# A change to a kernel

A Trainium2 kernel in Tile. Each change is traced through the code before it is run; then its result is given, and at the end why.

## The inputs

From the reference program:

~~~python
D_MODEL = 1024
BATCH = 1
SEQ = 1024
DEPTH = 1
CHUNK = 64
LEFT_CHUNKS = 8
BAND = (LEFT_CHUNKS + 1) * CHUNK
ATT_HEADS = 8
ATT_HEAD_DIM = 64
ATT_WIDTH = ATT_HEADS * ATT_HEAD_DIM
MAX_REL_DIST = 128
SGU_CHUNK = 128
SGU_GROUPS = 4
SGU_WIDTH = 512
SGU_GROUP_DIM = SGU_WIDTH // SGU_GROUPS
N_BRANCHES = 2
IN_WIDTH = 3 * ATT_WIDTH + 2 * SGU_WIDTH + N_BRANCHES * D_MODEL
D_FF = -(-(8 * D_MODEL) // (3 * 256)) * 256
EPS = 1e-6
kernel_name = "hybrid_chunk_attn_sgu_block"
_first_inputs = setup_inputs
_narrow_inputs = setup_inputs
~~~

The reference program's inputs, by name, type and shape:

~~~text
x: float32 [1, 1024, 1024]
norm_mix: float32 [1, 1024]
w_in: float32 [1, 1024, 4608]
att_rel_bias: float32 [1, 8, 257]
sgu_norm_gain: float32 [1, 512]
sgu_norm_bias: float32 [1, 512]
sgu_w: float32 [1, 4, 128, 128]
sgu_b: float32 [1, 4, 128]
w_br_att: float32 [1, 512, 1024]
w_br_sgu: float32 [1, 512, 1024]
b_gate: float32 [1, 2, 1024]
w_out: float32 [1, 1024, 1024]
norm_ffn: float32 [1, 1024]
w_ffn_in: float32 [1, 1024, 5632]
w_ffn_out: float32 [1, 2816, 1024]
norm_final: float32 [1024]
~~~

## The kernel

This version passes the check below. Parts that the changes do not touch are left out, as marked.

~~~python
from contextlib import ExitStack
import numpy as np
import concourse.bass as bass
import concourse.tile as tile
from concourse import mybir
from concourse._compat import with_exitstack
from concourse.masks import make_identity
F32 = mybir.dt.float32
F32R = mybir.dt.float32r
AF = mybir.ActivationFunctionType
OP = mybir.AluOpType
P = 128
D = 1024
S = 1024
KB = D // P
HALF = 512
NT = S // P
HEADS = 8
DH = 64
PAIRS = HEADS // 2
BANDT = 5
GROUPS = 4
DFF = 2816
FB = DFF // P
PARTS = 3
LAST = FB - 6 * PARTS
EPS = 1e-6
NEG = -1e30
GELU_A = 0.044715
GELU_C = 0.7978845608028654
@with_exitstack
def encoder_block(ctx: ExitStack, tc: tile.TileContext, xT, w_in, w_v, w_vs, w_att, w_sgu, w_out,
                  w_ffn_in, w_ffn_out, rel, sgu_wT, sgu_rows, sgu_b, vecs, out):
    nc = tc.nc
    PSUM = bass.MemoryType.PSUM
    const = ctx.enter_context(tc.tile_pool(name="const", bufs=1))
    slots = ctx.enter_context(tc.tile_pool(name="slots", bufs=36))
    wpool = ctx.enter_context(tc.tile_pool(name="wpool", bufs=2))
    tmps = ctx.enter_context(tc.tile_pool(name="tmps", bufs=5))
    small = ctx.enter_context(tc.tile_pool(name="small", bufs=4))
    dram = ctx.enter_context(tc.tile_pool(name="dram", bufs=1, space=bass.MemoryType.DRAM))
    mixer = ctx.enter_context(ExitStack())
    more = mixer.enter_context(tc.tile_pool(name="more", bufs=3))
    ps_d = ctx.enter_context(tc.tile_pool(name="ps_d", bufs=3, space=PSUM))
    banks = ctx.enter_context(ExitStack())
    ps_w = banks.enter_context(tc.tile_pool(name="ps_w", bufs=1, space=PSUM))
    ctx.enter_context(tc.manual_schedule())
    def slot(name, shape=(P, S), dt=F32, pool=slots):
        return pool.tile(list(shape), dt, name=name, tag="slot")
    def tmp(name, shape=(P, HALF), dt=F32):
        return tmps.tile(list(shape), dt, name=name, tag="tmp")
    psum = {"wide": ps_w, "dense": [ps_d], "n": 0}
    def dense_ps(name):
        pools = psum["dense"]
        psum["n"] += 1
        return pools[psum["n"] % len(pools)].tile([P, HALF], F32, name=name, tag="dense")
    def wide_ps(name, tag, shape=(P, S)):
        if psum["wide"] is None:
            return dense_ps(name)
        return psum["wide"].tile(list(shape), F32, name=name, tag=tag)
    units = []
    def block(name, src, cols, keep=None):
        units.append(dict(name=name, src=src, cols=cols, keep=keep))
        return units[-1]
    state = {"dma": 0, "split": 0}
    def two_slots(name, pool=slots):
        return [slot(f"{name}_{part}", dt=F32R, pool=pool) for part in ("hi", "lo")]
    def hi_lo_slot(name):
        t = slot(name, (P, 2, HALF), F32R)
        return t[:, 0], t[:, 1]
    def weight_parts(name, pool=wpool):
        return [pool.tile([P, D], F32R, name=f"{name}_{part}", tag=part) for part in ("hi", "lo")]
    def dma_to(n):
        while state["dma"] < min(n, len(units)):
            u = units[state["dma"]]
            u["raw"] = wpool.tile([P, u["cols"]], F32, name=u["name"] + "_raw", tag="raw")
            nc.sync.dma_start(u["raw"], u["src"])
            state["dma"] += 1
    def split_to(n):
        while state["split"] < min(n, len(units)):
            u = units[state["split"]]
            dma_to(state["split"] + 1)
            u["hi"], u["lo"] = (u["keep"] or weight_parts)(u["name"])
            u["hi"], u["lo"] = u["hi"][:, :u["cols"]], u["lo"][:, :u["cols"]]
            nc.scalar.copy(u["hi"], u["raw"])
            nc.gpsimd.tensor_tensor(out=u["lo"], in0=u["raw"], in1=u["hi"].bitcast(F32), op=OP.subtract)
            state["split"] += 1
    def begin(u):
        n = units.index(u)
        split_to(n + 1)
        dma_to(n + 3)
        split_to(n + 2)
    def split(dst, src, lo_engine=None):
        hi, lo = dst
        nc.scalar.copy(hi, src)
        (lo_engine or nc.gpsimd).tensor_tensor(out=lo, in0=src, in1=hi.bitcast(F32), op=OP.subtract)
    def passes(u, k, rhs):
        hi, lo = rhs
        wh, wl = u["hi"][:, k * P:(k + 1) * P], u["lo"][:, k * P:(k + 1) * P]
        return ((wh, hi), (wh, lo), (wl, hi))
    def half_unit(u, rhs, s, ps):
        kc = len(rhs)
        for k in range(kc):
            for i, (w, x) in enumerate(passes(u, k, rhs[k])):
                nc.tensor.matmul(ps, w, x[:, s], start=k == 0 and i == 0, stop=k == kc - 1 and i == 2)
                yield
    pending = []
    def late_ops(keep, n=None):
        while len(pending) > keep and n != 0:
            if next(pending[0], 0) == 0:
                pending.pop(0)
            elif n is not None:
                n -= 1
    def dense(u, rhs, evac):
        begin(u)
        for half in range(2):
            ps = dense_ps(f"{u['name']}_{half}")
            s = slice(half * HALF, (half + 1) * HALF)
            late_ops(1)
            yield from half_unit(u, rhs, s, ps)
            ops = evac(half, s, ps)
            if ops is not None:
                pending.append(ops)
    def drain(*gens):
        for g in gens:
            for _ in g:
                pass
    qw, kw, uw = {}, {}, {}
    for j in range(PAIRS):
        qw[j] = block(f"wq{j}", w_in[j], D)
        kw[j] = block(f"wk{j}", w_in[4 + j], D)
        if j == 0:
            vw = [block(f"wv{i}", w_v[i], D, keep=two_slots) for i in range(4)]
    for g in range(GROUPS):
        uw[g] = block(f"wu{g}", w_in[8 + g], D)
    gw = {}
    bw = {}
    for b, wb in enumerate((w_att, w_sgu)):
        for j in range(KB):
            gw[b, j] = block(f"wg{b}_{j}", w_in[12 + 8 * b + j], D)
            bw[b, j] = block(f"wb{b}_{j}", wb[j], HALF)
            if b == 0 and j == 1:
                vsw = [block(f"wvs{i}", w_vs[i], D, keep=lambda n, i=i: two_slots(n, late if i < 3 else more)) for i in range(4)]
    ow = [[block(f"wo{half}_{j}", w_out[j], D) for j in range(KB)] for half in range(2)]
    vec = const.tile([P, 40], F32, name="vec")
    nc.scalar.dma_start(vec, vecs)
    g_mix, g_ffn, g_fin, b_gate = vec[:, 0:8], vec[:, 8:16], vec[:, 16:24], vec[:, 24:40]
    ident = const.tile([P, P], F32, name="ident")
    make_identity(nc, ident)
    ones = const.tile([P, 1], F32, name="ones")
    nc.gpsimd.memset(ones, 1.0)
    minus_half = const.tile([P, NT], F32, name="minus_half")
    nc.gpsimd.memset(minus_half, -0.5)
    def inverse_rms(name, ss, n):
        a = small.tile([P, n], F32, name=name + "_a", tag="rms_a")
        y = small.tile([P, n], F32, name=name + "_y", tag="rms_y")
        t = small.tile([P, n], F32, name=name + "_t", tag="rms_t")
        nc.vector.tensor_scalar(a, ss, 1.0 / D, EPS, op0=OP.mult, op1=OP.add)
        return newton(y, a, t)
    def newton(y, a, t):
        nc.gpsimd.tensor_tensor(out=y, in0=a, in1=minus_half[:, :a.shape[1]], op=OP.pow)
        nc.vector.scalar_tensor_tensor(t, y, -0.5, y, op0=OP.mult, op1=OP.mult)
        nc.vector.tensor_tensor(out=t, in0=t, in1=a, op=OP.mult)
        nc.vector.scalar_tensor_tensor(y, t, 1.5, y, op0=OP.add, op1=OP.mult)
        return y
    def sum_features(name, acc, n, tag="v"):
        ps = wide_ps(name, tag, (P, HALF if tag == "v" else S))
        for i in range(n):
            nc.tensor.matmul(ps[:, i:i + 1], acc[:, i * P:(i + 1) * P], ones, start=True, stop=True)
        return ps[:, :n]
    def spread(cols, ps, n):
        for i in range(n):
            nc.tensor.transpose(ps[:, i * P:(i + 1) * P], cols[:, i:i + 1].to_broadcast([P, P]), ident)
    xg = []
    acc = slot("acc")
    def load_x(k):
        xk = slot(f"x{k}")
        nc.sync.dma_start(xk, xT[k * P:(k + 1) * P, :])
        hi, lo = slot(f"xh{k}", dt=F32R), slot(f"xl{k}", dt=F32R)
        xg.append((hi, lo))
        nc.scalar.activation(hi, xk, AF.Copy, scale=g_mix[:, k:k + 1])
        return xk
    def square_x(k, xk):
        hi, lo = xg[k]
        nc.vector.scalar_tensor_tensor(lo, xk, g_mix[:, k:k + 1], hi.bitcast(F32), op0=OP.mult, op1=OP.subtract)
        q = acc if k == 0 else slot(f"xq{k}")
        nc.scalar.activation(q, xk, AF.Square)
        if k:
            nc.vector.tensor_tensor(out=acc, in0=acc, in1=q, op=OP.add)
    def load_first(u, c0, c1):
        s = slice(c0, c1)
        if c0 == 0:
            for part in ("raw", "hi", "lo"):
                u[part] = wpool.tile([P, D], F32 if part == "raw" else F32R, name=u["name"] + part, tag=part)
        nc.sync.dma_start(u["raw"][:, s], u["src"][:, s])
        nc.scalar.copy(u["hi"][:, s], u["raw"][:, s])
        nc.gpsimd.tensor_tensor(out=u["lo"][:, s], in0=u["raw"][:, s], in1=u["hi"][:, s].bitcast(F32), op=OP.subtract)
    warm = small.tile([P, 1], F32, name="warm", tag="warm", bufs=1)
    nc.scalar.activation(warm, ones, AF.Square)
# ... lines 200 to 208 left out
    for k in range(2, KB):
        square_x(k, load_x(k))
        if k >= 6:
            split_to(k - 3)
    dma_to(6)
    split_to(6)
    first = [dense_ps("q0a"), dense_ps("q0b"), dense_ps("k0a"), wide_ps("k0b", "v", (P, HALF))]
    for k in range(KB):
        for i, u in enumerate((qw[0], kw[0])):
            for n, (w, x) in enumerate(passes(u, k, xg[k])):
                for half in range(2):
                    nc.tensor.matmul(first[2 * i + half], w, x[:, half * HALF:(half + 1) * HALF],
                                     start=k == 0 and n == 0, stop=k == KB - 1 and n == 2)
    ss = sum_features("ss1", acc, NT, "t")
    def project(ps, pieces, t):
        for k in range(KB):
            u, i = pieces[k // 2], k % 2
            wh, wl = (u[part][:, i * HALF:(i + 1) * HALF] for part in ("hi", "lo"))
            hi, lo = (x[:, t * P:(t + 1) * P] for x in xg[k])
            for n, (a, b) in enumerate(((hi, wh), (hi, wl), (lo, wh))):
                nc.tensor.matmul(ps, a, b, start=k == 0 and n == 0, stop=k == KB - 1 and n == 2)
                yield
    dma_to(6)
    split_to(6)
    v = [(slot(f"vh{i}", (P, 2, HALF), F32R), slot(f"vl{i}", (P, 2, HALF), F32R)) for i in range(NT // 2)]
    rstd = slot("rstd")
    rstd_tok = const.tile([P, NT], F32, name="rstd_tok")
    def head_operands(j):
        return {n: slot(f"{n}{j}", dt=F32R) for n in ("qa", "qb", "ka", "kb", "kl")}
    def q_evac(o):
        def evac(half, s, ps):
            t = tmp("qt")
            nc.vector.scalar_tensor_tensor(t, ps, DH ** -0.5, rstd[:, s], op0=OP.mult, op1=OP.mult)
            yield 1
            nc.scalar.copy(o["qa"][:DH, s], t[:DH])
            yield 1
            nc.scalar.copy(o["qb"][DH:, s], t[DH:])
            yield 1
            nc.gpsimd.tensor_tensor(out=o["qa"][DH:, s], in0=t[:DH], in1=o["qa"][:DH, s].bitcast(F32), op=OP.subtract)
            nc.gpsimd.tensor_tensor(out=o["qb"][:DH, s], in0=t[DH:], in1=o["qb"][DH:, s].bitcast(F32), op=OP.subtract)
        return evac
    def k_evac(o):
        def evac(half, s, ps):
            t = tmp("kt")
            nc.vector.tensor_tensor(out=t, in0=ps, in1=rstd[:, s], op=OP.mult)
            yield 1
            nc.scalar.copy(o["ka"][:DH, s], t[:DH])
            yield 1
            nc.scalar.copy(o["kb"][DH:, s], t[DH:])
            yield 1
            nc.vector.tensor_copy(o["ka"][DH:, s], o["ka"][:DH, s].bitcast(F32))
            yield 1
            nc.vector.tensor_copy(o["kb"][:DH, s], o["kb"][DH:, s].bitcast(F32))
            yield 1
            for n, r in (("ka", slice(0, DH)), ("kb", slice(DH, P))):
                nc.gpsimd.tensor_tensor(out=o["kl"][r, s], in0=t[r], in1=o[n][r, s].bitcast(F32), op=OP.subtract)
        return evac
    nc.vector.tensor_copy(rstd_tok, inverse_rms("rms1", ss, NT))
    qk = {0: head_operands(0)}
    for i in range(NT // 2):
        ps = wide_ps(f"v{i}", "st"[i % 2], (P, 2, HALF))
        for n in range(2):
            drain(project(ps[:, n], vw, 2 * i + n))
            if i == 0 and n == 0:
                ps2 = wide_ps("rstd1", "t")
                spread(rstd_tok, ps2, NT)
                nc.scalar.copy(rstd, ps2)
        if i:
            dma_to(6 + i)
            split_to(5 + i)
        if i == 0:
            for evac, tiles in ((q_evac(qk[0]), first[:2]), (k_evac(qk[0]), first[2:])):
                for half in range(2):
                    drain(evac(half, slice(half * HALF, (half + 1) * HALF), tiles[half]))
        for n in range(2):
            t = 2 * i + n
            hi, lo = (x[:, n] for x in v[i])
            nc.scalar.activation(hi, ps[:, n], AF.Copy, scale=rstd_tok[:, t:t + 1])
            nc.vector.scalar_tensor_tensor(lo, ps[:, n], rstd_tok[:, t:t + 1], hi.bitcast(F32),
                                           op0=OP.mult, op1=OP.subtract)
    att = [slot(f"att{j}", pool=more if j else slots) for j in range(PAIRS)]
    biases = {}
    band = BANDT * P
    def load_bias(h):
        b = apool.tile([P, band], F32, name=f"bias{h}", tag="bias", bufs=4)
        nc.sync.dma_start(b[:, 3 * P:], rel[h])
        nc.gpsimd.tensor_copy(b[:, :3 * P], b[:, 3 * P:3 * P + 1].to_broadcast([P, 3 * P]))
        nc.gpsimd.memset(b[DH:, :64], NEG)
        nc.gpsimd.memset(b[:DH, band - 64:], NEG)
        biases[h] = b
    steps = [(2 * j + n, (t + 4 * n) % NT) for j in range(PAIRS) for t in range(NT) for n in range(2)]
    live = {}
    def scores(i):
        h, t = steps[i]
        nb = min(t + 1, BANDT)
        w = nb * P
        k0 = (t + 1) * P - w
        o = qk[h // 2]
        q, k, r = ((o["qa"], o["ka"], slice(0, DH)), (o["qb"], o["kb"], slice(DH, P)))[h % 2]
        parts = 2 if nb == BANDT else 1
        c = w // parts
        ps = wide_ps(f"s{i}", "s", (P, 2, HALF))
        qs = slice(t * P, (t + 1) * P)
        for a in range(parts):
            ks = slice(k0 + a * c, k0 + (a + 1) * c)
            nc.tensor.matmul(ps[:, a, :c], q[:, qs], k[:, ks], start=True, stop=False)
            nc.tensor.matmul(ps[:, a, :c], q[r, qs], o["kl"][r, ks], start=False, stop=True)
        p = apool.tile([P, band], F32, name=f"p{i}", tag="p")
        low, tot, inv = (small.tile([P, 1], F32, name=f"{n}{i}", tag=n) for n in ("low", "tot", "inv"))
        bias = biases[h][:, band - w:]
        nc.vector.tensor_tensor_reduce(
            out=p[:, :w].rearrange("p (a c) -> p a c", a=parts), in0=ps[:, :parts, :c],
            in1=bias.rearrange("p (a c) -> p a c", a=parts), scale=-1.0, scalar=3e38,
            op0=OP.add, op1=OP.min, accum_out=low)
        live[i] = dict(p=p[:, :w], low=low, tot=tot, inv=inv, nb=nb)
    def exponents(i):
        e = live[i]
        nc.scalar.activation(e["p"], e["p"], AF.Exp, bias=e["low"], scale=-1.0, accum_out=e["tot"])
        nc.vector.reciprocal(e["inv"], e["tot"])
        nc.vector.tensor_scalar(e["p"], e["p"], e["inv"], None, op0=OP.mult)
    def turn(i):
        e = live[i]
        ps = wide_ps(f"t{i}", "t")
        for b in range(e["nb"]):
            nc.tensor.transpose(ps[:, b * P:(b + 1) * P], e["p"][:, b * P:(b + 1) * P], ident)
        w = e["nb"] * P
        hi, lo = (apool.tile([P, band], F32R, name=f"pt{n}{i}", tag=f"pt{n}") for n in "hl")
        nc.scalar.copy(hi[:, :w], ps[:, :w])
        nc.vector.tensor_tensor(out=lo[:, :w], in0=ps[:, :w], in1=hi[:, :w].bitcast(F32), op=OP.subtract)
        e["pt"] = (hi, lo)
    def values(i):
        h, t = steps[i]
        e = live.pop(i)
        hi, lo = e["pt"]
        ps = wide_ps(f"o{i}", "v", (P, HALF))[:DH, :P]
        nb = e["nb"]
        for b in range(nb):
            kt = t - nb + 1 + b
            vh, vl = (x[:, kt % 2, h * DH:(h + 1) * DH] for x in v[kt // 2])
            bs = slice(b * P, (b + 1) * P)
            for n, (x, y) in enumerate(((vh, hi), (vh, lo), (vl, hi))):
                nc.tensor.matmul(ps, x, y[:, bs], start=b == 0 and n == 0, stop=b == nb - 1 and n == 2)
        r = slice((h % 2) * DH, (h % 2) * DH + DH)
        nc.vector.tensor_copy(att[h // 2][r, t * P:(t + 1) * P], ps)
    def project_pair(j):
        qk[j] = head_operands(j)
        yield from dense(qw[j], xg, q_evac(qk[j]))
        yield from dense(kw[j], xg, k_evac(qk[j]))
    def gelu_ops(x):
        a = tmp("gelu")
        def cubic():
            nc.scalar.activation(a, x, AF.Square)
            yield 1
            nc.vector.tensor_scalar(a, a, GELU_A, 1.0, op0=OP.mult, op1=OP.add)
            yield 1
            nc.gpsimd.tensor_tensor(out=a, in0=a, in1=x, op=OP.mult)
            yield 1
        def rest(dst):
            nc.scalar.activation(a, a, AF.Tanh, scale=GELU_C)
            yield 1
            nc.vector.scalar_tensor_tensor(dst, a, 1.0, x, op0=OP.add, op1=OP.mult)
            yield 1
        return cubic, rest
    gu = []
    def project_u(g):
        gu.append(slot(f"gu{g}"))
        def evac(half, s, ps):
            x = tmp("ux")
            nc.vector.tensor_tensor(out=x, in0=ps, in1=rstd[:, s], op=OP.mult)
            yield 1
            cubic, rest = gelu_ops(x)
            yield from cubic()
            yield from rest(gu[g][:, s])
        yield from dense(uw[g], xg, evac)
    def take(gen, n):
        for _ in range(n):
            if next(gen, 0) == 0:
                return
    with tc.tile_pool(name="apool", bufs=2) as apool:
        load_bias(0)
        load_bias(1)
        filler = iter(())
        for i in range(len(steps) + 2):
            if i % (2 * NT) == 0 and i < len(steps):
                drain(filler)
                late_ops(0)
                j = i // (2 * NT) + 1
                filler = project_pair(j) if j < PAIRS else (x for g in range(GROUPS) for x in project_u(g))
            share = 8 if i < 2 or i >= len(steps) else 3 if j < PAIRS else 5
            if i < len(steps):
                if i % NT == 4 and j < PAIRS:
                    load_bias(2 * j + i // NT % 2)
                scores(i)
            take(filler, share)
            late_ops(0, 1)
            if 1 <= i <= len(steps):
                turn(i - 1)
            if i < len(steps):
                exponents(i)
            take(filler, share)
            late_ops(0, 1 if j < PAIRS else 2)
            if i >= 2:
                values(i - 2)
        drain(filler)
        late_ops(0)
    late = mixer.enter_context(tc.tile_pool(name="late", bufs=6))
    vh = []
    rows = slot("rows", (P, 2, HALF))
    nc.sync.dma_start(rows, sgu_rows.partition_broadcast(P))
    mix = slot("mix", (P, 2, GROUPS, P), pool=more)
    nc.sync.dma_start(mix[:, 0], sgu_wT)
    nc.sync.dma_start(mix[:, 1], sgu_b.partition_broadcast(P))
    for g in range(GROUPS):
        nc.gpsimd.affine_select(out=mix[:, 0, g], in_=mix[:, 0, g], pattern=[[1, P]], compare_op=OP.is_ge,
                                fill=0.0, base=0, channel_multiplier=-1)
    def gate_values():
        split_to(units.index(vsw[-1]) + 1)
        vh.extend(slot(f"vs{i}", (P, 2, HALF)) for i in range(NT // 2))
        agg = small.tile([P, NT, 2], F32, name="agg", tag="agg", bufs=1)
        scale = small.tile([P, NT], F32, name="lnr", tag="lnr", bufs=1)
        rest = {}
        def gelu_end(t):
            y = vh[t // 2][:, t % 2]
            drain(rest.pop(t)(y))
            stats = small.tile([P, 6], F32, name=f"stats{t}", tag="stats")
            nc.vector.bn_stats(stats, y)
            nc.vector.bn_aggr(agg[:, t], stats)
        def deviations(t0, n):
            a, s = (small.tile([P, n], F32, name=f"ln{x}{t0}", tag=f"ln{x}") for x in "as")
            r = scale[:, t0:t0 + n]
            nc.vector.tensor_scalar(a, agg[:, t0:t0 + n, 1], 0.25, EPS, op0=OP.mult, op1=OP.add)
            newton(r, a, s)
            nc.vector.tensor_scalar(r, r, 0.5, None, op0=OP.mult)
        def normalize(t):
            y = vh[t // 2][:, t % 2]
            nc.vector.scalar_tensor_tensor(y, y, agg[:, t, 0:1], rows[:, 0], op0=OP.subtract, op1=OP.mult)
            nc.vector.scalar_tensor_tensor(y, y, scale[:, t:t + 1], rows[:, 1], op0=OP.mult, op1=OP.add)
        for t in range(NT):
            ps = dense_ps(f"vs{t}")
            drain(project(ps, vsw, t))
            x = tmp("vsx")
            nc.scalar.activation(x, ps, AF.Copy, scale=rstd_tok[:, t:t + 1])
            cubic, rest[t] = gelu_ops(x)
            drain(cubic())
            if t:
                gelu_end(t - 1)
            if t == 4:
                deviations(0, 4)
            if t > 4:
                normalize(t - 5)
                after = units.index(vsw[-1]) + 1
                dma_to(after + t - 4)
                split_to(after + t - 5)
        normalize(3)
        yield 1
        gelu_end(NT - 1)
        yield 1
        deviations(4, 4)
        yield 1
        for t in range(4, NT):
            normalize(t)
            yield 1
    sgu = []
    def mix_positions(g):
        pair = two_slots(f"sgu{g}", late if g < 3 else more)
        sgu.append(pair)
        mp = wide_ps(f"mix{g}", "st"[g % 2], (P, NT, P))
        for t in range(NT):
            nc.tensor.matmul(mp[:, t], vh[t // 2][:, t % 2, g * P:(g + 1) * P], mix[:, 0, g], start=True, stop=True)
        for half in range(2):
            s = slice(half * HALF, (half + 1) * HALF)
            m = tmp("mixed")
            nc.vector.tensor_tensor(out=m.rearrange("p (n t) -> p n t", n=4), in0=mp[:, 4 * half:4 * half + 4],
                                    in1=mix[:, 1, g][:, None, :].to_broadcast([P, 4, P]), op=OP.add)
            nc.vector.scalar_tensor_tensor(m, m, 0.5, gu[g][:, s], op0=OP.mult, op1=OP.mult)
            split([d[:, s] for d in pair], m)
    attT = []
    for j in range(PAIRS):
        attT.append(two_slots(f"attT{j}"))
        split(attT[j], att[j], nc.vector)
    m0, merged = [], ([], [])
    def gate_evac(b, j, gate):
        def evac(half, s, ps):
            gate[half] = tmp("gate")
            nc.vector.tensor_tensor(out=gate[half], in0=ps, in1=rstd[:, s], op=OP.mult)
            nc.scalar.activation(gate[half], gate[half], AF.Sigmoid, bias=b_gate[:, 8 * b + j:8 * b + j + 1])
        return evac
    def branch_evac(b, j, gate):
        def evac(half, s, ps):
            if b:
                merged[half].append(hi_lo_slot(f"merged{half}_{j}"))
            elif half == 0:
                m0.append(slot(f"m0_{j}"))
            if b == 0:
                nc.vector.tensor_tensor(out=m0[j][:, s], in0=ps, in1=gate[half], op=OP.mult)
                return
            last = j == KB - 1
            if last and half:
                split_to(units.index(ow[0][1]) + 1)
            m = tmp("merged")
            nc.vector.tensor_tensor(out=m, in0=ps, in1=gate[half], op=OP.mult)
            (nc.vector if last else nc.gpsimd).tensor_tensor(out=m, in0=m, in1=m0[j][:, s], op=OP.add)
            split(merged[half][j], m, nc.vector)
        return evac
    ending = iter(())
    for b, rhs in enumerate((attT, sgu)):
        for j in range(KB):
            gate = {}
            for n, _ in enumerate(dense(gw[b, j], xg, gate_evac(b, j, gate))):
                if n % 6 == 5:
                    next(ending, 0)
            drain(dense(bw[b, j], rhs, branch_evac(b, j, gate)))
            if b == 0 and j == 1:
                ending = gate_values()
                next(ending)
            if b == 0 and 2 <= j < 2 + GROUPS:
                mix_positions(j - 2)
    mixer.close()
    banks.close()
    ps_f = ctx.enter_context(tc.tile_pool(name="ps_f", bufs=5, space=PSUM))
    psum.update(wide=None, dense=[ps_d] * 3 + [ps_f] * 5, n=-1)
    ffn = ctx.enter_context(ExitStack())
    fpool = ffn.enter_context(tc.tile_pool(name="fpool", bufs=2))
    def ftmp(name):
        return fpool.tile([P, HALF], F32, name=name, tag="ftmp", bufs=6)
    h = []
    h_dram = dram.tile([KB, P, S], F32, name="h_dram")
    act_dram = dram.tile([FB, P, S], F32, name="act_dram")
    halves = (slice(0, HALF), slice(HALF, S))
    def add_squares(acc, x, first, engine):
        if first:
            nc.scalar.activation(acc, x, AF.Square)
            return
        q = tmp("sq")[:, :x.shape[1]]
        nc.scalar.activation(q, x, AF.Square)
        engine.tensor_tensor(out=acc, in0=acc, in1=q, op=OP.add)
    def residual(j):
        if j < KB:
            h.append(slot(f"h{j}"))
            nc.sync.dma_start(h[j], xT[j * P:(j + 1) * P, :])
    def operand(name):
        return [[slot(f"{name}{part}{i}", (P, 2, HALF), F32R) for i in range(2)] for part in "hl"]
    def put(name, k, src, lo_engine):
        split([x[k // 2][:, k % 2] for x in right[name]], src, lo_engine)
    right = {}
    exact = [slot(f"exact{i}", (P, 2, HALF)) for i in range(KB // 2)]
    def normed(k, s, bc, dst):
        nc.vector.scalar_tensor_tensor(dst, h[k][:, s], g_ffn[:, k:k + 1], bc, op0=OP.mult, op1=OP.mult)
    AHEAD = 4
    order = [("1", 0)] + [x for f in range(1, AHEAD) for x in (("1", f), ("2", f - 1))] + [("2", AHEAD - 1)]
    for f in range(FB):
        order += [("5", f)] * (f == 0 or f >= AHEAD) + [("6", f), ("3", f), ("7", f)]
        if f + 1 < AHEAD:
            order += [("5", f + 1), ("4", f)]
# ... lines 563 to 566 left out
    moving = {"1": "b11", "2": "b21", "3": "b22", "4": "t4", "5": "t1", "6": "t2", "7": "t3"}
    raws, sums, parts, state_f = {}, {}, {}, {"next": 0}
    def load_raw(f, i):
        name = f"f{'gu'[i]}{f}"
        pool = (fpool, wpool)[i if f < 2 else 1 - f % 2]
        t = slot(name) if 2 <= f < AHEAD else pool.tile([P, D], F32, name=name, tag="raw")
        nc.sync.dma_start(t, w_ffn_in[i * FB + f])
        raws.setdefault(f, []).append(t)
    def load_pair(f):
        if f < FB:
            load_raw(f, 0)
            load_raw(f, 1)
    def combine(name, op, x, y):
        t = fpool.tile([P, HALF], F32, name=name, tag="sum", bufs=3)
        nc.vector.tensor_tensor(out=t, in0=x, in1=y, op=op)
        return t
    def prepare_to(n):
        while state_f["next"] < min(n, len(order)):
            i = state_f["next"]
            p, f = order[i]
            if i % 2 == 0:
# ... lines 588 to 597 left out
            else:
                src = {"1": g0, "2": g1, "4": u1}[p]
            c = slice(i % 2 * HALF, (i % 2 + 1) * HALF)
            split([x[:, c] for x in parts[i // 2]], src)
            if (p, f) == ("7", 1):
                load_pair(5)
            if p == "4" and (f == 1 or f > 3):
                load_pair(4 if f == 1 else f + 2)
            state_f["next"] += 1
    acc = [ftmp("acc0"), ftmp("acc1")]
    residual(0)
    stream = [(half, j) for half in range(2) for j in range(KB)]
    begin(ow[0][0])
    for n, (half, j) in enumerate(stream):
        s = halves[half]
        if half == 0:
            residual(j + 1)
        ps = dense_ps(f"wo{half}_{j}")
        drain(half_unit(ow[half][j], merged[half], halves[0], ps))
        if n + 1 < len(stream):
            begin(ow[stream[n + 1][0]][stream[n + 1][1]])
        if n == KB + 3:
# ... lines 620 to 637 left out
        if half == 1:
            nc.sync.dma_start(h_dram[j], h[j])
            for k in ((), (0,), (1, 2), (3, 4), (5, 6), (7,), (), ())[j]:
# ... lines 641 to 643 left out
                blk = exact[k // 2][:, k % 2]
                normed(k, halves[0], bc, blk)
                put(name, k % 4, blk, nc.vector)
    live = {}
    def product(i):
# ... lines 649 to 655 left out
        for k in range(4):
            hi, lo = (x[k // 2][:, k % 2] for x in right[moving[p]])
            ws = slice(k * P, (k + 1) * P)
            for n, (w, x) in enumerate(((wh, hi), (wh, lo), (wl, hi))):
                nc.tensor.matmul(e[name], w[:, ws], x, start=first and k == 0 and n == 0,
                                 stop=k == 3 and n == 2, skip_group_check=True)
        if i % 2:
            del parts[i // 2]
    def store_act(f, half, x):
        nc.sync.dma_start(act_dram[f][:, halves[half]], x)
    def collect(i):
        p, f = order[i]
        e = live[f]
        if p == "1":
            if f < 2:
                e["sg"] = [ftmp(f"p1_{f}"), ftmp(f"g0_{f}")]
            else:
                t = slot(f"sg{f}", (P, 2, HALF))
                e["sg"] = [t[:, 0], t[:, 1]]
            nc.scalar.copy(e["sg"][0], e["c1"])
        elif p == "2":
            nc.scalar.activation(e["sg"][1], e["c1"], AF.Silu)
        elif p == "5":
            e["p15"] = ftmp(f"p15_{f}")
            nc.scalar.copy(e["p15"], e["c3"])
            nc.gpsimd.tensor_tensor(out=e["p15"], in0=e["p15"], in1=e["sg"][0], op=OP.add)
        elif p == "6":
            e["g"] = tmp(f"g{f}")
# ... lines 684 to 687 left out
        elif p == "7":
            u = tmp(f"u1_{f}")
            nc.vector.tensor_tensor(out=u, in0=e["c2"], in1=e["p15"], op=OP.add)
            nc.vector.tensor_tensor(out=u, in0=u, in1=e["g"], op=OP.mult)
            store_act(f, 1, u)
        else:
            u = tmp(f"u0_{f}")
            nc.vector.tensor_tensor(out=u, in0=e["c2"], in1=e["sg"][0], op=OP.add)
            nc.vector.tensor_tensor(out=u, in0=u, in1=e["sg"][1], op=OP.mult)
            store_act(f, 0, u)
            del live[f]
    b12, t12, b22 = [], [], []
    def at(tiles, k):
        return tiles[k // 2][:, k % 2]
    def fill(tiles, name):
        tiles.extend(slot(f"{name}{i}", (P, 2, HALF)) for i in range(2))
    def put_low(low):
        engine, lo, src, hi = low.pop(0)
        engine.tensor_tensor(out=lo, in0=src, in1=hi, op=OP.subtract)
    def other_operands(bc):
        low = []
        def put_later(name, k, src):
            hi, lo = (x[k // 2][:, k % 2] for x in right[name])
            nc.scalar.copy(hi, src)
            low.append((nc.vector if k % 2 else nc.gpsimd, lo, src, hi.bitcast(F32)))
            if len(low) > 1:
                put_low(low)
        fill(b12, "b12")
        fill(t12, "t12")
        right["t1"] = operand("t1")
        for k in range(4):
            normed(k, halves[1], bc, at(b12, k))
            nc.vector.tensor_tensor(out=at(t12, k), in0=at(b12, k), in1=at(exact, k), op=OP.subtract)
            put_later("t1", k, at(t12, k))
            yield 1
        fill(b22, "b22f")
        right["t2"] = operand("t2")
        for k in range(4):
            normed(4 + k, halves[1], bc, at(b22, k))
            nc.vector.tensor_tensor(out=at(t12, k), in0=at(b22, k), in1=at(t12, k), op=OP.subtract)
            put_later("t2", k, at(t12, k))
# ... lines 729 to 733 left out
        for name, tiles, x, y in (("t3", b12, b22, b12), ("t4", exact[2:], exact[2:], t12)):
# ... lines 735 to 740 left out
    others = iter(())
    last_pair = order.index(("4", FB - 2))
    for i in range(last_pair - 5):
        prepare_to(i + 4)
# ... lines 745 to 750 left out
        if i == 1:
            bc = dense_ps("bc2_1")
            spread(cols, bc, 4)
            others = other_operands(bc)
        take(others, (0, 2, 1, 2, 1, 2, 2, 2, 2, 3, 2, 2)[i] if i < 12 else 2)
    order_g = [(0, 0, "1")] + [x for r in range(1, 4) for x in ((0, r, "1"), (0, r - 1, "2"))] + [(0, 3, "2")]
    order_g += [(c, r, p) for c in range(PARTS) for r in range(4) for p in ("1652734" if c else "65734")]
    fo = [block(f"fo{j}", w_ffn_out[j][:, PARTS * 6 * P:], LAST * P, keep=hi_lo_slot) for j in range(KB)]
    staged, right_g, act = {}, {}, {}
    W3 = 3 * P
    def stage_act(f):
        staged[f] = slot(f"stage{f}")
        nc.sync.dma_start(staged[f], act_dram[f])
    def operands_g(c):
        low = []
        one, two = ([staged.pop(6 * c + 3 * i + k) for k in range(3)] for i in range(2))
        x = {n: [t[:, halves[h]] for t in ts] for n, ts, h in
             (("b11", one, 0), ("b12", one, 1), ("b21", two, 0), ("b22", two, 1))}
        x.update(t1=x["b11"], t2=x["b11"], t3=x["b12"], t4=x["b21"])
        sums = dict(t1=("b12", "b11"), t2=("b22", "t1"), t3=("b22", "b12"), t4=("b21", "t2"))
        n = 0
        for name in ("b11", "t1", "t2", "b21", "t3", "b22", "t4") if c else ("b11", "b21", "t1", "t2", "t3", "b22", "t4"):
            right_g[c, name] = []
            for k in range(3):
# ... lines 775 to 778 left out
                hi, lo = hi_lo_slot(f"{name}_{c}_{k}")
                right_g[c, name].append((hi, lo))
                nc.scalar.copy(hi, src)
                low.append((nc.vector if n % 3 == 2 else nc.gpsimd, lo, src, hi.bitcast(F32)))
                n += 1
                if len(low) > 1:
                    put_low(low)
                yield 1
        put_low(low)
    rows_g, parts_g, sums_g, state_g = {}, {}, {}, {"next": 0}
    def load_rows(n):
        c, r = n // 4, n % 4
        if c < PARTS:
            rows_g[c, r] = []
            for j in (2 * r, 2 * r + 1):
                t = slot(f"fo{c}_{j}") if r % 2 or n == 2 else wpool.tile([P, D], F32, name=f"fo{c}_{j}", tag="raw")
                nc.sync.dma_start(t[:, :2 * W3], w_ffn_out[j][:, c * 2 * W3:(c + 1) * 2 * W3])
                rows_g[c, r].append(t)
    def prepare_g(n):
        while state_g["next"] < min(n, len(order_g)):
            i = state_g["next"]
            c, r, p = order_g[i]
            s_g = sums_g.setdefault(r, {})
            (a11, a12), (a21, a22) = ((t[:, :W3], t[:, W3:2 * W3]) for t in rows_g[c, r])
            def combine(name, op, x, y):
                t = tmp(f"{name}_{i}")[:, :W3]
                nc.vector.tensor_tensor(out=t, in0=x, in1=y, op=op)
                return t
# ... lines 807 to 813 left out
            else:
                src = {"1": a11, "2": a12, "4": a22, "5": s_g.get("s1")}[p]
            t = wpool.tile([P, D], F32R, name=f"g{i}", tag=("hi", "lo")[i % 2])
            parts_g[i] = t[:, :W3], t[:, HALF:HALF + W3]
            split(parts_g[i], src)
            if p == "4":
                load_rows(4 * c + r + 2 if c else {0: 4, 3: 5}.get(r, 4 * PARTS))
            state_g["next"] += 1
    moving_g = {"1": "b11", "2": "b21", "3": "b22", "4": "t4", "5": "t1", "6": "t2", "7": "t3"}
    banks_g = {}
    def product_g(i):
        c, r, p = order_g[i]
        name, first = {"1": ("c1", True), "2": ("c1", False), "5": ("c3", True), "3": ("c3", False),
                       "6": ("c2", True), "7": ("c2", False), "4": ("c2", False)}[p]
        if first:
            banks_g[name, r] = dense_ps(f"{name}_{c}_{r}")
        wh, wl = parts_g.pop(i)
        for k, (hi, lo) in enumerate(right_g[c, moving_g[p]]):
            ws = slice(k * P, (k + 1) * P)
            for n, (w, x) in enumerate(((wh, hi), (wh, lo), (wl, hi))):
                nc.tensor.matmul(banks_g[name, r], w[:, ws], x, start=first and k == 0 and n == 0,
                                 stop=k == 2 and n == 2, skip_group_check=True)
# ... lines 836 to 840 left out
        name, row, half = {"1": ("c1", None, None), "2": ("c1", 0, 0), "5": ("c3", 1, 1), "3": ("c3", 0, 1),
                           "6": ("c2", 0, 1), "7": ("c2", 1, 1), "4": ("c2", 1, 0)}[p]
# ... lines 843 to 848 left out
    def split_act(f):
        act[f] = two_slots(f"act{f}")
        split(act[f], staged.pop(f), nc.vector)
# ... lines 852 to 864 left out
        take(coming, 2 if order[i] in (("5", FB - 1), ("6", FB - 1), ("3", FB - 1)) else 1)
# ... lines 866 to 873 left out
    gpool = ctx.enter_context(tc.tile_pool(name="gpool", bufs=1))
    h_all = gpool.tile([P, KB, S], F32, name="h_all", tag="h")
    h = [h_all[:, j] for j in range(KB)]
    first_g = gpool.tile([P, 4, HALF], F32, name="first_g", tag="first")
# ... lines 878 to 893 left out
        take(coming, 2 if i in (1, 3, 5, 6, 7, 8, 9, 10, 18, 22) else 1)
# ... lines 895 to 905 left out
        ps = wide_ps(f"ss3_{i}", "v")
# ... lines 907 to 912 left out
        ps = dense_ps(f"bc3_{i}")[:, :b - a]
        spread(cols, ps, n)
        rstd = tmp(f"rstd3_{i}")[:, :b - a]
# ... lines 916 to 945 left out
def _blocks(w):
    k, n = w.shape[0] // P, w.shape[1] // P
    return np.ascontiguousarray(w.reshape(k, P, n, P).transpose(2, 1, 0, 3).reshape(n, P, k * P))
def _pieces(w):
    return np.ascontiguousarray(w.reshape(4, 2, P, HALF).transpose(0, 2, 1, 3).reshape(4, P, 2 * HALF))
def kernel(**inputs):
# ... lines 952 to 954 left out
    w_in = a["w_in"][0]
# ... lines 956 to 975 left out
    aps = {n[3:]: nc.dram_tensor(n, v.shape, mybir.dt.from_np(v.dtype), kind="ExternalInput").ap()
           for n, v in arrays.items()}
    out = nc.dram_tensor("out", (D, S), F32, kind="ExternalOutput").ap()
# ... lines 979 to 983 left out
~~~

## The check

Each version is built for the chip and then run in the instruction-level simulator with its race detector on. The run must end, and the outputs must be finite and agree with the reference within bounds. A version can fail by a data race, a semaphore race, a deadlock, NaN or inf, wrong values, a read of memory that it has not written, or a refusal by the build. The simulator fills memory that was never written with NaN and refuses most reads of bytes that still belong to an earlier tile. Tile gives a tile its slot at its first write; tiles of one tag take their slots in the order in which the code first writes them, while other ready work may be reordered; a deadlock over slots is found when the kernel is built.

## Change 1, to the kernel above

~~~diff
--- before.py
+++ after.py
@@ -1,4 +1,5 @@
 from contextlib import ExitStack
+from itertools import chain
 import numpy as np
 import concourse.bass as bass
 import concourse.tile as tile
@@ -24,6 +25,7 @@
 FB = DFF // P
 PARTS = 3
 LAST = FB - 6 * PARTS
+SHARES = (((5, 4), (5, 4)), ((5, 4), (5, 4)), ((3, 3), (3, 3)), ((5, 4), (5, 4)))
 EPS = 1e-6
 NEG = -1e30
 GELU_A = 0.044715
@@ -40,7 +42,7 @@
     small = ctx.enter_context(tc.tile_pool(name="small", bufs=4))
     dram = ctx.enter_context(tc.tile_pool(name="dram", bufs=1, space=bass.MemoryType.DRAM))
     mixer = ctx.enter_context(ExitStack())
-    more = mixer.enter_context(tc.tile_pool(name="more", bufs=3))
+    more = mixer.enter_context(tc.tile_pool(name="more", bufs=4))
     ps_d = ctx.enter_context(tc.tile_pool(name="ps_d", bufs=3, space=PSUM))
     banks = ctx.enter_context(ExitStack())
     ps_w = banks.enter_context(tc.tile_pool(name="ps_w", bufs=1, space=PSUM))
@@ -49,6 +51,7 @@
         return pool.tile(list(shape), dt, name=name, tag="slot")
     def tmp(name, shape=(P, HALF), dt=F32):
         return tmps.tile(list(shape), dt, name=name, tag="tmp")
+    halves = (slice(0, HALF), slice(HALF, S))
     psum = {"wide": ps_w, "dense": [ps_d], "n": 0}
     def dense_ps(name):
         pools = psum["dense"]
@@ -131,8 +134,8 @@
         kw[j] = block(f"wk{j}", w_in[4 + j], D)
         if j == 0:
             vw = [block(f"wv{i}", w_v[i], D, keep=two_slots) for i in range(4)]
-    for g in range(GROUPS):
-        uw[g] = block(f"wu{g}", w_in[8 + g], D)
+        for g in {1: (0,), 2: (1,), 3: (2, 3)}.get(j, ()):
+            uw[g] = block(f"wu{g}", w_in[8 + g], D)
     gw = {}
     bw = {}
     for b, wb in enumerate((w_att, w_sgu)):
@@ -140,7 +143,7 @@
             gw[b, j] = block(f"wg{b}_{j}", w_in[12 + 8 * b + j], D)
             bw[b, j] = block(f"wb{b}_{j}", wb[j], HALF)
             if b == 0 and j == 1:
-                vsw = [block(f"wvs{i}", w_vs[i], D, keep=lambda n, i=i: two_slots(n, late if i < 3 else more)) for i in range(4)]
+                vsw = [block(f"wvs{i}", w_vs[i], D, keep=lambda n, i=i: two_slots(n, late if i < 3 else slots)) for i in range(4)]
     ow = [[block(f"wo{half}_{j}", w_out[j], D) for j in range(KB)] for half in range(2)]
     vec = const.tile([P, 40], F32, name="vec")
     nc.scalar.dma_start(vec, vecs)
@@ -286,7 +289,7 @@
             nc.scalar.activation(hi, ps[:, n], AF.Copy, scale=rstd_tok[:, t:t + 1])
             nc.vector.scalar_tensor_tensor(lo, ps[:, n], rstd_tok[:, t:t + 1], hi.bitcast(F32),
                                            op0=OP.mult, op1=OP.subtract)
-    att = [slot(f"att{j}", pool=more if j else slots) for j in range(PAIRS)]
+    att = []
     biases = {}
     band = BANDT * P
     def load_bias(h):
@@ -371,7 +374,7 @@
         return cubic, rest
     gu = []
     def project_u(g):
-        gu.append(slot(f"gu{g}"))
+        gu.append(slot(f"gu{g}", pool=more if g < 2 else slots))
         def evac(half, s, ps):
             x = tmp("ux")
             nc.vector.tensor_tensor(out=x, in0=ps, in1=rstd[:, s], op=OP.mult)
@@ -380,6 +383,11 @@
             yield from cubic()
             yield from rest(gu[g][:, s])
         yield from dense(uw[g], xg, evac)
+    early = []
+    def early_gate(half, s, ps):
+        if not early:
+            early.append(slot("early"))
+        nc.vector.tensor_tensor(out=early[0][:, s], in0=ps, in1=rstd[:, s], op=OP.mult)
     def take(gen, n):
         for _ in range(n):
             if next(gen, 0) == 0:
@@ -392,21 +400,23 @@
             if i % (2 * NT) == 0 and i < len(steps):
                 drain(filler)
                 late_ops(0)
-                j = i // (2 * NT) + 1
-                filler = project_pair(j) if j < PAIRS else (x for g in range(GROUPS) for x in project_u(g))
-            share = 8 if i < 2 or i >= len(steps) else 3 if j < PAIRS else 5
+                j = i // (2 * NT)
+                att.append(slot(f"att{j}", pool=more if j in (1, 2) else slots))
+                filler = chain(*((project_pair(1), project_u(0)), (project_pair(2), project_u(1)), (project_pair(3),),
+                                 (project_u(2), project_u(3), dense(gw[0, 0], xg, early_gate)))[j])
+            share = SHARES[j][i % 2]
             if i < len(steps):
-                if i % NT == 4 and j < PAIRS:
-                    load_bias(2 * j + i // NT % 2)
+                if i % NT == 4 and j + 1 < PAIRS:
+                    load_bias(2 * j + 2 + i // NT % 2)
                 scores(i)
-            take(filler, share)
+            take(filler, share[0])
             late_ops(0, 1)
             if 1 <= i <= len(steps):
                 turn(i - 1)
             if i < len(steps):
                 exponents(i)
-            take(filler, share)
-            late_ops(0, 1 if j < PAIRS else 2)
+            take(filler, share[1])
+            late_ops(0, 1 + (j == PAIRS - 1))
             if i >= 2:
                 values(i - 2)
         drain(filler)
@@ -418,10 +428,10 @@
     mix = slot("mix", (P, 2, GROUPS, P), pool=more)
     nc.sync.dma_start(mix[:, 0], sgu_wT)
     nc.sync.dma_start(mix[:, 1], sgu_b.partition_broadcast(P))
-    for g in range(GROUPS):
-        nc.gpsimd.affine_select(out=mix[:, 0, g], in_=mix[:, 0, g], pattern=[[1, P]], compare_op=OP.is_ge,
-                                fill=0.0, base=0, channel_multiplier=-1)
     def gate_values():
+        for g in range(GROUPS):
+            nc.gpsimd.affine_select(out=mix[:, 0, g], in_=mix[:, 0, g], pattern=[[1, P]], compare_op=OP.is_ge,
+                                    fill=0.0, base=0, channel_multiplier=-1)
         split_to(units.index(vsw[-1]) + 1)
         vh.extend(slot(f"vs{i}", (P, 2, HALF)) for i in range(NT // 2))
         agg = small.tile([P, NT, 2], F32, name="agg", tag="agg", bufs=1)
@@ -468,10 +478,9 @@
         for t in range(4, NT):
             normalize(t)
             yield 1
-    sgu = []
+    sgu = [None] * GROUPS
     def mix_positions(g):
-        pair = two_slots(f"sgu{g}", late if g < 3 else more)
-        sgu.append(pair)
+        pair = sgu[g] = two_slots(f"sgu{g}", more if g == 1 else late)
         mp = wide_ps(f"mix{g}", "st"[g % 2], (P, NT, P))
         for t in range(NT):
             nc.tensor.matmul(mp[:, t], vh[t // 2][:, t % 2, g * P:(g + 1) * P], mix[:, 0, g], start=True, stop=True)
@@ -514,15 +523,24 @@
     for b, rhs in enumerate((attT, sgu)):
         for j in range(KB):
             gate = {}
-            for n, _ in enumerate(dense(gw[b, j], xg, gate_evac(b, j, gate))):
-                if n % 6 == 5:
+            if b or j:
+                for n, _ in enumerate(dense(gw[b, j], xg, gate_evac(b, j, gate))):
+                    if (b, j) == (0, 1) and n % 12 == 11:
+                        split_to(units.index(vsw[n // 12]) + 1)
+                    if n % 9 == 8:
+                        next(ending, 0)
+            else:
+                for half, s in enumerate(halves):
+                    gate[half] = early[0][:, s]
+                    nc.scalar.activation(gate[half], gate[half], AF.Sigmoid, bias=b_gate[:, :1])
+            for n, _ in enumerate(dense(bw[b, j], rhs, branch_evac(b, j, gate))):
+                if n % 9 == 8:
                     next(ending, 0)
-            drain(dense(bw[b, j], rhs, branch_evac(b, j, gate)))
             if b == 0 and j == 1:
                 ending = gate_values()
                 next(ending)
-            if b == 0 and 2 <= j < 2 + GROUPS:
-                mix_positions(j - 2)
+            if b == 0 and 3 <= j < 3 + GROUPS:
+                mix_positions((2, 3, 0, 1)[j - 3])
     mixer.close()
     banks.close()
     ps_f = ctx.enter_context(tc.tile_pool(name="ps_f", bufs=5, space=PSUM))
@@ -534,7 +552,6 @@
     h = []
     h_dram = dram.tile([KB, P, S], F32, name="h_dram")
     act_dram = dram.tile([FB, P, S], F32, name="act_dram")
-    halves = (slice(0, HALF), slice(HALF, S))
     def add_squares(acc, x, first, engine):
         if first:
             nc.scalar.activation(acc, x, AF.Square)
~~~

### Trace

1. Hunks in order.
- Imports `chain`; adds `SHARES`.
- `more` grows from 3 to 4 slots of tag "slot".
- `halves` moves up, and its later definition goes.
- The `wu` units are interleaved: wu0 after wk1, wu1 after wk2, wu2 and wu3 after wk3.
- The parts of `vsw[3]` move from `more` to `slots`.
- `att` is built inside the loop: att1 and att2 in `more`, att0 and att3 in `slots`.
- gu0 and gu1 move to `more`.
- New `early_gate` and tile `early` in `slots`.
- The attention loop redefines `j`, the fillers, the shares and the bias index.
- `affine_select` moves into `gate_values`.
- sgu1 is in `more`, the other pairs in `late`.
- The gate loop uses `early` for (0,0), splits `vsw` earlier, steps `ending` differently, and mixes groups in order 2,3,0,1 at j=3..6.

2. Unit order. It is wq0 0, wk0 1, wv 2–5, wq1 6, wk1 7, wu0 8, wq2 9, wk2 10, wu1 11, wq3 12, wk3 13, wu2 14, wu3 15, wg0_0 16, wb0_0 17, wg0_1 18, wb0_1 19, wvs 20–23, wg0_2 24. The v loop ends at `dma_to(9)`, `split_to(8)`, so 6 and 7 hold the two hi/lo slots and 8 sits in raw. The fillers consume 6,7,8, then 9,10,11, then 12,13, then 14,15,16. `begin(n)` splits n+1 into the slot of n−1, whose matmuls are already written. Consumption follows unit order.

3. Indices. `j` is 0..3 at i=0,16,32,48 and stays 3 at i=64,65, so `SHARES[j]` is in range. Biases: i=4 gives 0+2+0=2, i=12 gives 3, i=20 gives 4, i=44 gives 4+2+1=7, and i=52 loads none. These match the old `2*j` with j one larger. `values(i - 2)` reads `att[h // 2]`: step 16 (pair 1) is valued at i=18, and att1 was appended at i=16. `qk[j+1]` is finished by `drain(filler)` and `late_ops(0)` before its first `scores`.

4. Filler length. One `dense` yields 2×24=48. For j=0 the filler has 144 yields and receives 9 per trip, 144 over 16 trips. For j=3 it has 144 yields over 18 trips. `early_gate` is no generator and returns None, so nothing is queued. Both halves of `early` are written before the final drain ends, ahead of the Sigmoid that reads them.

5. Can `tmps` (5 slots) or `ps_d` (3 banks) deadlock with a `gelu` evacuation pending? `late_ops(1)` at each half start leaves at most one unfinished generator, and only `pending[0]` advances. So at most "ux" and "gelu", or one "qt"/"kt", are live. A bank is reused three halves later, when its reader has been drained. This closes.

6. `more` in attention, by first write. att1 is written at i=18. gu0's matmuls fill i≈10–15 and its `rest` writes by i=16. gu1 is written by i=32 and att2 at i=34. That is four tiles in four slots. `mix` is the fifth. Its DMA on the sync queue needs att1 or att2 released, and their last readers are `split(attT[j], att[j], nc.vector)`, written after that DMA but on ScalarE and VectorE.

7. Does anything on those engines wait on `mix` before the splits? The GpSimd `affine_select` now comes later, in `gate_values`. The splits need only `slots` space and `att`. The weight DMAs behind `mix` (unit 19 onward) are needed only after the splits. There is no cycle provided `slots` has room.

8. `slots` count, 36 available. During j=0: xg 16, rstd 1, v 8, qk0 5, qk1 5 and att0 1 make 36. At j=1, qk0 is released after step 15's scores, before qk2 is first written, so 36 again. At j=3: 16+1+8+qk3 5+att0 = 31, plus gu2, gu3, att3 and early make 35. It fits.

9. After attention: xg 16, rstd, att0, att3, gu2, gu3, early make 22, and `rows` makes 23. The eight attT tiles raise this to 31, less att0 and att3, so 29. m0_0 is added and `early` is released after both `branch_evac` halves, so 29. The `vsw[3]` pair makes 31, m0_1 32, and vs0 to vs2 35. This fits.

10. `vsw[3]` is released after the last `project` in `gate_values` and vs3 is written, leaving 34. m0_2 makes 35 and m0_3 makes 36. `mix_positions(2)` after j=3 releases gu2 (35), m0_4 makes 36, `mix_positions(3)` releases gu3 (35), and m0_5 makes 36.

11. Where does m0_6 go? `mix_positions(0)` at j=5 releases gu0, which lives in `more`. Before it the live tiles are xg 16, rstd 1, attT 8, vs 4, m0_0..5 6 = 35, plus `rows`. `rows` is last read by `normalize(7)`, stepped through `ending`. `ending` needs 7 calls: `gelu_end`, `deviations`, four `normalize`, one to finish. At j=2, the gate loop gives 5 (n=8,17,26,35,44) and the branch loop of 24 yields gives 2. So `rows` is gone by j=2, and step 10 counted one too many from there: m0_5 leaves 35. m0_6 makes 36. `mix_positions(1)` at j=6 releases the four vs tiles, leaving 32, and m0_7 fits. All `normalize` calls also precede the first mix at j=3.

12. `late`, 6 slots: vsw0–2 take six, released by the projections. sgu2, sgu3 and sgu0 then take six. In `more`, after the splits: gu0, gu1, mix and one free slot. gu0 is released at j=5, leaving two free. At j=6 sgu1 hi and lo take both while gu1 and mix are live, which makes 4. It fits exactly.

13. Early `vsw` split: n=11,23,35,47 index vsw0..3. The first call splits unit 20; 19 is already split by `begin(18)`. Raw slots rotate after each GpSimd subtract. `vsw` parts bypass the hi/lo tags, so wg0_1 and wb0_1 stay resident. `begin(19)` then fetches up to unit 21, already done.

14. Values: `b_gate[:, :1]` equals column 8·0+0. `sgu[g]` is indexed by group. The mask is applied before the first mix matmul at j=3.

15. SBUF per partition during attention, in bytes: slots 36×4096=147456, wpool 6×4096=24576, tmps 10240, more 16384, apool bias 4×2560 + 3×2×2560 = 25600. That sums to 224256. const adds about 800 and small about 1000, giving about 226000. The Trainium skill, page "SBUF — State Buffer", gives 224 KiB active (229376 bytes) and about 208 KiB (212992) after the descriptor scratch. The passing version, at about 221900, already exceeds 212992, so that reserve is not fully taken here. The total fits 229376 by about 3300 bytes. The builder setup lies in `kernel`, left out, so the exact limit cannot be read.

16. Weighing. No race, stale read or slot cycle follows from the printed lines. The riskiest point is the extra 4096 bytes of `more`, which fits the active size narrowly. Next is the fourth `more` slot taken by sgu1, closed by the order `(2, 3, 0, 1)` releasing gu0 first. The forecast is a pass.

Verdict before the run: it passes the check (chance of passing: 66 in 100).

### Result

The version passed the check.

## Why change 1 passed

A near version deadlocked:

~~~text
DeadlockException: Deadlock detected!
Tile m0_5_4536 (needed by I-4537, InstTensorTensor from kernel.py::513) is waiting for a slot of tag 'slot' of pool 'slots' (bufs=36); all of that tag's slots are held by attT0_hi_3618, attT0_lo_3619, attT1_hi_3622, attT1_lo_3623, attT2_hi_3626, attT2_lo_3627, attT3_hi_3630, attT3_lo_3631, gu2_2828, gu3_3057, m0_0_3655, m0_1_3768, m0_2_4203, m0_3_4300, m0_4_4418, rstd_326, vs0_3788, vs1_3789, vs2_3790, vs3_3791, xh0_99, xh1_118, xh2_133, xh3_142, xh4_151, xh5_160, xh6_169, xh7_184, xl0_100, xl1_119, xl2_134, xl3_143, xl4_152, xl5_161, xl6_170, xl7_185.
[cut]
~~~

From that version to this one:

~~~diff
--- before.py
+++ after.py
@@ -479,8 +479,7 @@
             normalize(t)
             yield 1
-    sgu = []
+    sgu = [None] * GROUPS
     def mix_positions(g):
-        pair = two_slots(f"sgu{g}", late if g < 3 else more)
-        sgu.append(pair)
+        pair = sgu[g] = two_slots(f"sgu{g}", more if g == 1 else late)
         mp = wide_ps(f"mix{g}", "st"[g % 2], (P, NT, P))
         for t in range(NT):
@@ -542,5 +541,5 @@
                 next(ending)
             if b == 0 and 3 <= j < 3 + GROUPS:
-                mix_positions(j - 3)
+                mix_positions((2, 3, 0, 1)[j - 3])
     mixer.close()
     banks.close()
~~~

The tightest place is the `slots` pool of 36 in the b=0 gate loop. The change moves gu0 and gu1 to `more` and leaves gu2 and gu3 in `slots`, so once `early`, `rows` and the `vsw[3]` pair are released, and until the last mix releases the vs tiles, only mixing groups 2 and 3 returns space there. The line `mix_positions((2, 3, 0, 1)[j - 3])` mixes them first. With `rows` and the `vsw[3]` pair released, m0_4 brings the count to 35 if gu2 is gone. After gu3 goes, m0_5 makes 35 and m0_6 makes 36. The vs tiles are released at j=6, so m0_7 fits.

The near version used `mix_positions(j - 3)`. At j=3 and j=4 it mixed groups 0 and 1, which free only `more`. The message lists the holders: xh and xl 16, attT 8, rstd 1, vs 4, m0_0 to m0_4 5, gu2 and gu3 2, total 36. m0_5 waits for a slot. From the code, the mix that would release gu2 came after the j=5 branch, and its VectorE reads of `gu[g]` stand behind the write of m0_5. The deciding rule comes from the message: a tile's first write waits while all slots of its tag are held. Tile found that deadlock while building, so no program resulted.

The original kernel also mixed in group order, but from j=2 with all four gu tiles in `slots`, so each mix freed one.

On a chip. No chip run of this version is shown, and a pass in the simulator leaves that open.

The trace in hindsight. Steps 10 and 11 decided it: they traced gu2 and gu3 leaving `slots` before m0_5 and m0_6. Step 10 is false from "m0_2 makes 35" on: `normalize(7)`, the last reader of `rows`, is written at n=8 of the j=2 branch loop, before the first write of m0_2. So m0_2 makes 34, m0_3 makes 35, and each later count in that step is one too high. Step 11 corrected this. Step 15 is not false: its sum of 224256 is right, and "about 226000" adds only estimates for `const` and `small`. That step rested on the left-out `kernel` lines; the build accepted the space, which settles the doubt. Step 16 ranked SBUF space and sgu1 in `more` as riskiest, while the near run shows the order matters first for m0_5 in `slots`.

To carry over. When a change moves some tiles of a group to another pool or delays their last reader, recount the live tiles of each full tag at every first write. Check that the releasing reader is written before the write that needs the slot, or that neither it nor anything ahead of it on its engine waits for that write or for work behind it.
